# A change to a kernel

A Trainium2 kernel in Tile. Each change is traced through the code before it is run; then its result is given, and at the end why.

## The inputs

From the reference program:

~~~python
D_MODEL = 2048
BATCH = 1
SEQ = 1024
DEPTH = 1
ATT_HEAD_DIM = D_MODEL // 16
ATT_HEADS = 8
ATT_KV_HEADS = 2
ATT_WIDTH = ATT_HEADS * ATT_HEAD_DIM
ATT_KV_WIDTH = ATT_KV_HEADS * ATT_HEAD_DIM
WINDOW = 128
ATT_BLOCK = 128
ROPE_THETA = 10000.0
M_HEADS = 4
M_V_DIM = D_MODEL // 8
M_QK_DIM = M_V_DIM // 2
M_WIDTH = M_HEADS * M_V_DIM
M_QK_WIDTH = M_HEADS * M_QK_DIM
M_CHUNK = 64
MIX_WIDTH = ATT_WIDTH + M_WIDTH
IN_SIZES = (ATT_WIDTH, ATT_KV_WIDTH, ATT_KV_WIDTH, M_QK_WIDTH, M_QK_WIDTH, M_WIDTH, M_WIDTH, 4 * M_HEADS)
IN_WIDTH = ATT_WIDTH + 2 * ATT_KV_WIDTH + 2 * M_QK_WIDTH + 2 * M_WIDTH + 4 * M_HEADS
N_EXPERTS = 16
EXPERT_FF = D_MODEL // 2
CAPACITY_FACTOR = 2
EPS = 1e-6
kernel_name = "hymba_style_swa_mlstm_ec_moe_encoder"
_drawn_inputs = setup_inputs
def setup_inputs(seed: int = 0) -> dict:
    key = jax.random.key(seed)
    ks = jax.random.split(key, 16)
    f32 = jnp.float32
    nrm = lambda k, shape, scale: jax.random.normal(k, shape, f32) * scale
    f_bias = jnp.linspace(3.0, 6.0, M_HEADS, dtype=f32)
    gate_noise = nrm(ks[5], (DEPTH, 4, M_HEADS), 0.1)
    b_gates = gate_noise + jnp.stack([jnp.zeros((M_HEADS,), f32), jnp.zeros((M_HEADS,), f32), f_bias, f_bias])[None]
    return {
        "x": nrm(ks[0], (BATCH, SEQ, D_MODEL), 1.0),
        "c": nrm(ks[1], (BATCH, D_MODEL), 1.0),
        "w_ada": nrm(ks[2], (DEPTH, D_MODEL, 6 * D_MODEL), 0.5 * D_MODEL ** -0.5),
        "b_ada": nrm(ks[3], (DEPTH, 6 * D_MODEL), 0.01),
        "w_in": nrm(ks[4], (DEPTH, D_MODEL, IN_WIDTH), D_MODEL ** -0.5),
        "b_gates": b_gates,
        "q_gain": 1.0 + nrm(ks[6], (DEPTH, ATT_HEAD_DIM), 0.1),
        "k_gain": 1.0 + nrm(ks[7], (DEPTH, ATT_HEAD_DIM), 0.1),
        "sink": nrm(ks[8], (DEPTH, ATT_HEADS), 1.0),
        "m_gain": 1.0 + nrm(ks[9], (DEPTH, M_WIDTH), 0.1),
        "w_out": nrm(ks[10], (DEPTH, MIX_WIDTH, D_MODEL), MIX_WIDTH ** -0.5),
        "w_router": nrm(ks[11], (DEPTH, D_MODEL, N_EXPERTS), D_MODEL ** -0.5),
        "w_gate": nrm(ks[12], (DEPTH, N_EXPERTS, D_MODEL, EXPERT_FF), D_MODEL ** -0.5),
        "w_up": nrm(ks[13], (DEPTH, N_EXPERTS, D_MODEL, EXPERT_FF), D_MODEL ** -0.5),
        "w_down": nrm(ks[14], (DEPTH, N_EXPERTS, EXPERT_FF, D_MODEL), EXPERT_FF ** -0.5),
    }
def setup_inputs(seed=0):
    import zlib
    import numpy as np
    out = dict(_drawn_inputs(seed))
    spreads = {}
    factors = {'b_ada': 5.603, 'q_gain': 8.0, 'k_gain': 8.0, 'sink': 8.0, 'm_gain': 4.556}
    for name, (base, spread) in spreads.items():
        noise = np.random.default_rng([zlib.crc32(name.encode()), seed]).standard_normal(out[name].shape)
        drawn = base * np.exp(spread * noise) if base else spread * noise
        out[name] = __import__('jax').numpy.asarray(drawn.astype(out[name].dtype))
    for name, factor in factors.items():
        out[name] = (out[name] * factor).astype(out[name].dtype)
    return out
~~~

## The kernel

This version passes the check below. Parts that the changes do not touch are left out, as marked.

~~~python
import math
from contextlib import ExitStack, nullcontext
import numpy as np
import concourse.bass as bass
import concourse.tile as tile
from concourse import mybir
from concourse._compat import with_exitstack
F32 = mybir.dt.float32
F32R = mybir.dt.float32r
BF = mybir.dt.bfloat16
I32 = mybir.dt.int32
AF = mybir.ActivationFunctionType
OP = mybir.AluOpType
AX = mybir.AxisListType
PSUM = bass.MemoryType.PSUM
D = 2048
S = 1024
DH = 128
KT = D // 128
NT = S // 128
IN_W = 4624
AQ, AK, AV, MQ, MK, MV, MO, MG = 0, 1024, 1280, 1536, 2048, 2560, 3584, 4608
EPS = 1e-6
QSCALE = DH ** -0.5
BIG = 1e30
# ... lines 26 to 34 stand in the diff
PACE, PACEQ = 1.75, 0.5
YB = 5
NLO = 3
def _dram(nc, name, shape, dt=F32):
    return nc.dram_tensor(name, shape, dt, kind="Internal").ap()
def view(ap, offset, dims):
    return bass.AP(tensor=ap.tensor, offset=ap.offset + offset, ap=dims)
class Filler:
    def __init__(self):
        self.queue = []
    def add(self, gen):
        self.queue.append(gen)
    def step(self, n=1):
        while n and self.queue:
            try:
                next(self.queue[0])
                n -= 1
            except StopIteration:
                self.queue.pop(0)
    def drain(self):
        while self.queue:
            self.step()
@with_exitstack
def tile_kernel(ctx: ExitStack, tc: tile.TileContext, x, c, w_ada, b_ada, w_in, b_gates, q_gain, k_gain, sink,
                m_gain, w_out, w_router, w_gate, w_up, w_down, cosT, sinT, ident_in, near, after, out,
# ... lines 60 to 82 left out
    consts = ctx.enter_context(tc.tile_pool(name="consts", bufs=1))
# ... lines 84 to 89 left out
    def rsqrt(dst, src, tmp):
        nc.scalar.activation(tmp, src, AF.Ln)
        nc.scalar.activation(dst, tmp, AF.Exp, scale=-0.5)
        nc.vector.tensor_mul(tmp, dst, dst)
        nc.vector.tensor_mul(tmp, tmp, src)
        nc.vector.tensor_scalar(tmp, tmp, -0.5, 1.5, op0=OP.mult, op1=OP.add)
        nc.vector.tensor_mul(dst, dst, tmp)
    def bank(tag="s", pool=None, dt=F32):
        pool = pool or (psA if tag == "acc" else psB)
        return pool.tile([128, 512], dt, name=tag, tag=tag)
    ident = consts.tile([128, 128], F32, name="ident")
    nc.scalar.dma_start(ident, ident_in)
# ... lines 102 to 121 left out
    nc.scalar.activation(ce, craw, AF.Exp, scale=-1.0)
# ... lines 123 to 131 left out
    pt = bank("t")
    nc.tensor.transpose(pt[:, 0:108], rows, ident[0:108, 0:108])
    nc.vector.tensor_copy(cols, pt[:, 0:108])
    nc.vector.tensor_scalar(qg, cols[:, 96:98], QSCALE, None, op0=OP.mult)
    nc.vector.tensor_copy(kg, cols[:, 98:100])
    ada_fill, att_fill = Filler(), Filler()
# ... lines 138 to 142 left out
    def quad(slot, dt=F32R):
        pool = mx if slot < 5 else hpool
        return pool.tile([128, 4, S], dt, name=f"quad{slot}", tag=f"quad{slot}")
# ... lines 146 to 150 left out
    def ada_unit(pool, u, rows_at_once, eng, alu):
        acc = pool.tile([128, 512], F32, name="ada_acc", bufs=2 if pool is ae else 1)
        for j0 in range(0, 16, rows_at_once):
# ... lines 154 to 156 left out
            for j in range(rows_at_once):
                k = j0 + j
                if k == 0:
                    alu.tensor_scalar(acc, t[:, j], csil[:, 0:1], None, op0=OP.mult)
                else:
                    alu.scalar_tensor_tensor(acc, t[:, j], csil[:, k:k + 1], acc, op0=OP.mult, op1=OP.add)
            yield None
        yield acc
    def ada_col(pool, u, dst, bcol, plus, rows_at_once, eng, ps=None, alu=nc.vector):
        acc = None
        for acc in ada_unit(pool, u, rows_at_once, eng, alu):
            if acc is None:
                yield
        ps = bank("t") if ps is None else ps
# ... lines 171 to 174 left out
    def ada_row(pool, u, rows_at_once, eng):
        col = pool.tile([128, 4], F32, name="ada_c", bufs=2)
        yield from ada_col(pool, u, col, b_col[:, 4 * u:4 * u + 4], 0.0, rows_at_once, eng)
        ps = bank("t")
        nc.tensor.transpose(ps[0:4, 0:128], col, ident)
# ... lines 180 to 183 left out
    ae_cm = tc.tile_pool(name="adae", bufs=3, side="right")
    ae = ae_cm.__enter__()
    ps_scale = bank("s")
    with tc.tile_pool(name="xp", bufs=1, side="right") as xp:
        epsc = xp.tile([128, 1], F32, name="epsc")
        nc.vector.memset(epsc, EPS)
        def x_scale(i):
# ... lines 191 to 194 left out
            for q in range(2):
                sq = wp.tile([128, 1024], BF, name="ev", tag="ev", bufs=2)
                nc.scalar.activation(sq, xt[:, q * 1024:(q + 1) * 1024], AF.Square, accum_out=ss[:, q:q + 1])
            nc.vector.tensor_scalar(ss[:, 4:5], ss[:, 0:1], ss[:, 1:2], 1.0 / D, op0=OP.add, op1=OP.mult)
            nc.scalar.activation(ss[:, 2:3], ss[:, 4:5], AF.Ln, bias=epsc)
            nc.vector.tensor_scalar(ss[:, 1:2], ss[:, 4:5], EPS, None, op0=OP.add)
            nc.scalar.activation(ss[:, 2:3], ss[:, 2:3], AF.Exp, scale=-0.5)
            nc.vector.tensor_scalar(ss[:, 3:4], ss[:, 2:3], ss[:, 2:3], ss[:, 1:2], op0=OP.mult, op1=OP.mult)
            nc.vector.tensor_scalar(ss[:, 3:4], ss[:, 3:4], -0.5, 1.5, op0=OP.mult, op1=OP.add)
            nc.vector.tensor_scalar(dg, ident, ss[:, 2:3], ss[:, 3:4], op0=OP.mult, op1=OP.mult)
            return xt, dg
        ahead = [x_scale(i) for i in range(XL)]
        for i in range(NT):
# ... lines 208 to 210 left out
            for q in range(4):
                ps = bank(XB[(4 * i + q) % len(XB)])
# ... lines 213 to 217 left out
                nc.scalar.copy(dst, p3)
# ... lines 219 to 221 left out
    bp_cm = tc.tile_pool(name="bias", bufs=1)
# ... lines 223 to 225 left out
    def gate_prep(pool):
# ... lines 227 to 235 left out
        nc.scalar.activation(gf, gf, AF.Exp, scale=-1.0)
# ... lines 237 to 263 left out
        rt = t64("grt", 16).rearrange("p (a c) -> p a c", a=2)
        for d in range(2):
            nc.sync.dma_start(rt[32 * d:32 * d + 4], view(red_d, 32 * d, [[8, 4], [64, 2], [1, 8]]))
# ... lines 267 to 269 left out
        for i in range(8):
            nc.vector.scalar_tensor_tensor(mp[0:4, i + 1:i + 2], mp[0:4, i:i + 1], rt[0:4, 1, i:i + 1],
                                           rt[0:4, 0, i:i + 1], op0=OP.max, op1=OP.add)
            j = 7 - i
            nc.vector.scalar_tensor_tensor(mp[32:36, j:j + 1], mp[32:36, j + 1:j + 2], rt[32:36, 1, j:j + 1],
                                           rt[32:36, 0, j:j + 1], op0=OP.max, op1=OP.add)
# ... lines 276 to 283 left out
        nc.vector.tensor_scalar(mcol[:, 2:3], mcol[:, 1:2], -1.0, None, op0=OP.mult)
        nc.scalar.activation(mcol[:, 3:4], mcol[:, 0:1], AF.Exp, bias=mcol[:, 2:3])
        nc.sync.dma_start(al_d, mcol[:, 3:4])
        e = t64("gf")
        nc.scalar.activation(e, M, AF.Exp, bias=mcol[:, 0:1], scale=-1.0)
        nc.sync.dma_start(e_d, e)
        nc.vector.tensor_add(b, b, M)
        nc.scalar.activation(b, b, AF.Exp, scale=-1.0)
        es = t64("gi")
        nc.scalar.activation(es, a, AF.Exp, bias=mcol[:, 2:3])
        nc.sync.dma_start(alb, view(al_d, 0, [[0, 128], [1, 64]]))
        yield
        ps = bank("t")
        for i, t in enumerate((a, b, es)):
            nc.tensor.transpose(ps[:, i * 64:(i + 1) * 64], t, ident[0:64, 0:64])
# ... lines 299 to 302 left out
    def split(raw, kt, width, scale, perm=False):
        n = raw.shape[1]
        hi = wp.tile([128, n, width], F32R, name="w_hi", tag="w_hi")
        lo = wp.tile([128, n, width], F32R, name="w_lo", tag="w_lo")
        if scale is None:
            nc.scalar.copy(hi, raw)
            nc.vector.tensor_sub(lo, raw, hi)
            return hi, lo
        for j in range(n):
            k = kt + j
            s = scale[k // 4][:, k % 4:k % 4 + 1]
            r, h, l = raw[:, j, :width], hi[:, j], lo[:, j]
            parts = [(r, h, l)]
            if perm:
                parts = [(paired(r, x, False), paired(h, x, True), paired(l, x, True)) for x in range(2)]
            for r, h, l in parts:
                nc.scalar.mul(h, r, s)
                nc.vector.scalar_tensor_tensor(l, r, s, h, op0=OP.mult, op1=OP.subtract)
        return hi, lo
    def bias_step(accv, raw, kt):
        for j in range(raw.shape[1]):
            s = sh1[:, kt + j:kt + j + 1]
            if kt + j == 0:
                nc.vector.tensor_scalar(accv, raw[:, j], s, None, op0=OP.mult)
            else:
                nc.vector.scalar_tensor_tensor(accv, raw[:, j], s, accv, op0=OP.mult, op1=OP.add)
    def load_w(pool, col0, width, kt, n, name, bufs=None):
        raw = pool.tile([128, n, width], F32, name=name, tag=name, bufs=bufs)
        nc.sync.dma_start(raw, view(w_in, kt * 128 * IN_W + col0, [[IN_W, 128], [128 * IN_W, n], [1, width]]))
        return raw
    def bias_cols(accv, nsub, perm=False):
        if perm:
            acc0, accv = accv, bp.tile([128, 256], F32, name="accq", tag="accq", bufs=1)
            for x in range(2):
                nc.scalar.copy(paired(accv, x, True), paired(acc0, x, False))
        ps = bank("t")
# ... lines 339 to 342 left out
        nc.scalar.copy(col[:, 0:nsub], ps[:, 0:nsub])
        return col
    def mm3(ps, ah, al, bh, bl, start, stop):
        nc.tensor.matmul(ps, ah, bh, start=start, stop=False)
        nc.tensor.matmul(ps, ah, bl, start=False, stop=False)
        return nc.tensor.matmul(ps, al, bh, start=False, stop=stop)
# ... lines 349 to 351 left out
    def block_T(col0, evac, shifted=True, before=None, pace=PACE, perm=False):
# ... lines 353 to 356 left out
        for kk in range(8):
# ... lines 358 to 360 left out
            raw = load_w(wp, col0, 256, kt, 2, "w_raw", bufs=4)
# ... lines 362 to 365 left out
            hi, lo = split(raw, kt, nsub * 128, sc1p, perm)
# ... lines 367 to 380 left out
    def block_N(col0, dst):
        accv = accv_tile(512)
        brow = bp.tile([128, 512], F32, name="brow", tag="brow", bufs=1)
        for th in range(2):
            accs = [bank("acc") for _ in range(4)]
            for kt in range(KT):
                raw = load_w(wp, col0, 512, kt, 1, "w_raw", bufs=4)
                hi, lo = split(raw, kt, 512, sc1p)
# ... lines 389 to 421 left out
    with tc.tile_pool(name="early", bufs=1, side="right") as ep:
# ... lines 423 to 431 left out
        for g in range(4):
            gg, hi = graw[:, :, 4 * g:4 * g + 4], gw[:, :, 32 * g:32 * g + 4]
# ... lines 434 to 444 left out
    ada_fill.drain()
    ae_cm.__exit__(None, None, None)
    def with_shift(col0, width, base, evac, perm=False):
        nsub = max(width // 128, 1)
        accv = accv_tile(width)
        for kk in range(8):
            t = ap.tile([128, 2, 512], F32, name="ada_w")
            raw = t[:, :, 0:width]
# ... lines 453 to 520 left out
        nc.scalar.activation(ps, ps, AF.Identity, bias=col)
# ... lines 522 to 525 left out
        nc.scalar.activation(ps, ps, AF.Identity, bias=col)
# ... lines 527 to 534 left out
    with tc.tile_pool(name="rope", bufs=1, side="right") as rp:
# ... lines 536 to 550 left out
        att_fill.drain()
    at_cm = tc.tile_pool(name="att", bufs=2, side="right")
    at = at_cm.__enter__()
    def attention():
        for g in range(2):
# ... lines 556 to 559 left out
            for n in range(NT):
                lo, hi = max(n - 1, 0), min(n + 2, NT)
# ... lines 562 to 567 left out
                P = []
                for h in range(4):
                    ps = bank("s")
                    nc.tensor.matmul(ps[:, 0:nk], q[:, h], kT[:, lo * 128:hi * 128], start=True, stop=True)
                    p = at.tile([128, 384], F32, name="P", tag="P", bufs=4)
                    nc.vector.tensor_tensor_reduce(p[:, 0:nk], ps[:, 0:nk], maskA[:, m0:m0 + nk], 1.0,
                                                   sinkb[:, 4 * g + h:4 * g + h + 1], op0=OP.add, op1=OP.max,
                                                   accum_out=st[:, 0, h:h + 1])
                    P.append(p)
                    if h % 2:
# ... lines 578 to 581 left out
                        for e in (h - 1, h):
                            nc.scalar.activation(P[e][:, 0:nk], P[e][:, 0:nk], AF.Exp, bias=st[:, 1, e:e + 1],
                                                 accum_out=st[:, 3, e:e + 1])
# ... lines 585 to 609 left out
        def mk_evac(sub, half, ps, col, b=b):
# ... lines 611 to 613 left out
        def mq_evac(sub, half, ps, col, b=b):
# ... lines 615 to 624 left out
    for b in range(4):
        def mo_evac(sub, half, ps, col, b=b):
            o = ev_tile()
            last_sigmoid[0] = nc.scalar.activation(o, ps, AF.Sigmoid, bias=col)
            nc.scalar.dma_start(smo_d[2 * b + sub, :, half * 512:(half + 1) * 512], o)
        block_T(MO + 256 * b, mo_evac)
    att_fill.drain()
    ada_fill.drain()
    with tc.issue_after(last_sigmoid[0].ins):
# ... lines 634 to 641 left out
    work = quad(0, F32)
    g1b = work[:, 0:2].rearrange("p a b -> p (a b)")
    mxh4, mxl4 = zip(*[(quad(a), quad(b)) for a, b in ((1, 3), (2, 4))])
    def mix_tile(k, raw=None):
        whole = raw is None
        if whole:
            raw = work[:, 2 + k % 2]
            nc.sync.dma_start(raw, mix_d[k])
        h, l = (t[k % 8 // 4][:, k % 4] for t in (mxh4, mxl4))
        n = S if whole else 512
        for ts in [slice(i, i + n) for i in range(0, S, n)]:
            nc.scalar.copy(h[:, ts], raw[:, ts])
            nc.vector.tensor_sub(l[:, ts], raw[:, ts], h[:, ts])
        return h, l
    raw_load = [None]
    def out_block(tg, nb, mixes, k0, accs=None, tts=range(4)):
        if k0 == 0 and tg == 1:
            nc.sync.dma_start(g1b[:, nb * 512:(nb + 1) * 512], view(mod_d, nb * 512, [[0, 128], [1, 512]]))
        begin = accs is None
        accs = accs or [bank("acc") for _ in tts]
        for k in range(8):
            raw = wp.tile([128, 1, 512], F32, name="w_raw", tag="w_raw", bufs=4)
            raw_load[0] = nc.sync.dma_start(raw[:, 0], w_out[(k0 + k) * 128:(k0 + k + 1) * 128,
                                                             nb * 512:(nb + 1) * 512])
            nc.gpsimd.tensor_mul(raw[:, 0], raw[:, 0], g1b[:, nb * 512:(nb + 1) * 512])
            hi, lo = split(raw, k, 512, None)
            if mixes[k] is None:
                mixes[k] = mix_tile(k0 + k)
            h, l = mixes[k]
            for acc, tt in zip(accs, tts):
                ts = slice((tg * 4 + tt) * 128, (tg * 4 + tt + 1) * 128)
                mm3(acc, h[:, ts], l[:, ts], hi[:, 0], lo[:, 0], begin and k == 0, k == 7 and k0 + tg + nb > 0)
            yield
        yield accs
    def mlstm(ml):
        msk = ml.tile([128, 2, 128], F32, name="msk", tag="msk", bufs=1)
        nc.sync.dma_start(msk, after)
        for h in range(4):
# ... lines 680 to 697 left out
            for c in range(NT):
                cs = slice(c * 128, (c + 1) * 128)
                if c % 4 == 0:
                    pk = bank("s")
                pks = pk[:, (c % 4) * 128:(c % 4 + 1) * 128]
                nc.tensor.transpose(pks, kT[:, cs], ident)
                for d in range(2):
# ... lines 705 to 707 left out
                    nc.scalar.mul(ke[:, d, cs], pks, gcol[:, 2, r:r + 1])
                if c % 4 == 3:
                    hf = slice((c - 3) * 128, (c + 1) * 128)
                    for d in range(2):
                        nc.scalar.activation(E[:, d, hf], E[:, d, hf], AF.Exp, scale=-1.0)
                        nc.gpsimd.tensor_mul(qe[:, d, hf], qT[:, hf], qe[:, d, hf])
                    yield
            for i in range(NT - 1):
                for d in range(2):
# ... lines 717 to 719 left out
                    pu = bank("s" if d else "t")
# ... lines 721 to 723 left out
                    else:
                        nc.vector.scalar_tensor_tensor(C[:, d, n], C[:, d, c], alb[:, r:r + 1], pu[:, 0:257],
                                                       op0=OP.mult, op1=OP.add)
                yield
            for g in range(2):
                hf = slice(g * 512, (g + 1) * 512)
                pq = bank("s")
# ... lines 731 to 736 left out
            for c in range(NT):
                cs = slice(c * 128, (c + 1) * 128)
                pn = []
                for d in range(2):
                    p = bank("s" if d else "t")
# ... lines 742 to 749 left out
                nc.vector.scalar_tensor_tensor(st[:, 2:4, c], den, -1.0, den, op0=OP.mult, op1=OP.max)
# ... lines 751 to 753 left out
                nc.scalar.mul(t1, pn[0][:, 0:256], st[:, 2, c:c + 1])
                nc.vector.scalar_tensor_tensor(hs[:, c], pn[1][:, 0:256], st[:, 3, c:c + 1], t1,
                                               op0=OP.mult, op1=OP.add)
                nc.scalar.activation(t1, hs[:, c], AF.Square, scale=1.0 / 16.0, accum_out=st[:, 4, c:c + 1])
# ... lines 758 to 761 left out
            for c in range(0, NT, 2):
                pT = bank("t")
                for i in range(2):
                    nc.scalar.mul(hs[:, c + i], hs[:, c + i], st[:, 6, c + i:c + i + 1])
                    for v in range(2):
                        nc.tensor.transpose(pT[:, v * 256 + i * 128:v * 256 + (i + 1) * 128],
                                            hs[:, c + i, v * 128:(v + 1) * 128], ident)
                for v in range(2):
                    o = smo[:, v, c * 128:(c + 2) * 128]
                    nc.vector.scalar_tensor_tensor(o, pT[:, v * 256:(v + 1) * 256],
                                                   cols[:, 100 + 2 * h + v:101 + 2 * h + v], o,
                                                   op0=OP.mult, op1=OP.mult)
# ... lines 774 to 780 left out
    with tc.tile_pool(name="ml", bufs=1, side="right") as ml:
        m_fill = Filler()
        m_fill.add(mlstm(ml))
        for tg, nb in [(1, 0), (1, 1), (1, 2), (1, 3), (0, 1), (0, 2), (0, 3), (0, 0)]:
                accs = None
                for k, accs in enumerate(out_block(tg, nb, mixes, 0)):
                    if accs is None and (tg == 0 or nb or k > 1):
                        m_fill.step(5)
                if tg + nb == 0:
                    held = accs
                    break
                for tt in range(4):
                    o = ev_tile()
                    r = (tg * 4 + tt) * 128
                    nc.sync.dma_start(o, x[r:r + 128, nb * 512:(nb + 1) * 512])
                    nc.vector.tensor_add(o, accs[tt], o)
                    nc.scalar.dma_start(pa_d[r:r + 128, nb * 512:(nb + 1) * 512], o)
        m_fill.drain()
# ... lines 799 to 803 left out
    rt = ctx.enter_context(tc.tile_pool(name="route", bufs=1, side="right"))
    ew = ctx.enter_context(tc.tile_pool(name="ew", bufs=8, side="right"))
    chunks = []
    def load_chunk(pool, tag, eng):
# ... lines 808 to 813 left out
        raw = pool.tile([128, 2, 1024], F32, name=tag, tag=tag)
        eng.dma_start(raw, view(src, off + 2 * half * ld, [[4 * ld, 128], [ld, 2], [1, 1024]]))
        chunks.append(raw)
# ... lines 817 to 819 left out
    o3_cm = tc.tile_pool(name="o3", bufs=2, side="right")
    o3 = o3_cm.__enter__()
# ... lines 822 to 826 left out
    pt = bank("t")
    nc.tensor.transpose(pt[:, 0:32], rows2, ident[0:32, 0:32])
    mcols = o3.tile([128, 32], F32, name="mcols", bufs=1)
    nc.vector.tensor_copy(mcols, pt[:, 0:32])
    pr = rt.tile([128, KT, 16], F32, name="hits", tag="hits", bufs=2)
    nc.vector.tensor_mul(pr, wr, mcols[:, 0:16, None].to_broadcast([128, KT, 16]))
    prs = o3.tile([128, 16], F32, name="prs", bufs=1)
    nc.vector.tensor_reduce(prs, pr.rearrange("p k e -> p e k"), axis=AX.X, op=OP.add)
    pt = bank("t")
    nc.tensor.matmul(pt[:, 0:16], ones, prs, start=True, stop=True)
    lbias = o3.tile([128, 16], F32, name="lbias", bufs=1)
    nc.vector.tensor_copy(lbias, pt[:, 0:16])
    nc.vector.tensor_scalar(mcols[:, 16:32], mcols[:, 16:32], 1.0, None, op0=OP.add)
    nc.vector.tensor_mul(wr, wr, mcols[:, 16:32, None].to_broadcast([128, KT, 16]))
    wr2 = o3.tile([128, KT, 32], F32R, name="wr2", bufs=1)
    nc.scalar.copy(wr2[:, :, 0:16], wr)
    nc.vector.tensor_sub(wr2[:, :, 16:32], wr, wr2[:, :, 0:16])
    fold = o3.tile([32, 16], F32, name="fold", bufs=1)
    nc.vector.tensor_add(fold, ident[0:32, 0:16], ident[0:32, 16:32])
    lgT = o3.tile([32, 4, 128], F32, name="lgT", bufs=1)
    sh2x = rt.tile([128, 16], F32, name="sh2x")
    sc2x = rt.tile([128, 16], F32, name="sc2x")
    for t, q in ((sh2x, 1), (sc2x, 2)):
        nc.sync.dma_start(t.rearrange("p (c j) -> p c j", c=4), view(mod_d, q * D, [[4, 128], [512, 4], [1, 4]]))
    nc.vector.tensor_scalar(sc2x, sc2x, 1.0, None, op0=OP.add)
    g2b = rt.tile([128, D], F32, name="g2b")
    nc.sync.dma_start(g2b, view(mod_d, 3 * D, [[0, 128], [1, D]]))
    ssq = o3.tile([128, NT, 4], F32, name="ssq", bufs=1)
    rs = rt.tile([128, 4, NT], F32, name="rs")
    aff = rt.tile([128, NT, 16], F32, name="aff")
    place = rt.tile([128, NT, 2], BF, name="place")
    info = rt.tile([128, NT, 16, 6], BF, name="info")
    rem = o3.tile([128, 4, 16], F32, name="rem", bufs=1)
    rrem = o3.tile([128, 4], F32, name="rrem", bufs=1)
    rpart = o3.tile([128, 4, 3], BF, name="rpart", bufs=1)
    iot = rt.tile([128, 128], F32, name="iot")
    nc.gpsimd.iota(iot, pattern=[[1, 128]], base=0, channel_multiplier=0, allow_small_or_imprecise_dtypes=True)
    pcol = o3.tile([128, 1], F32, name="pcol", bufs=1)
# ... lines 865 to 868 left out
    before = rt.tile([128, 128], BF, name="before")
    nc.gpsimd.memset(before, 1.0)
    nc.gpsimd.affine_select(before, before, pattern=[[-1, 128]], compare_op=OP.is_gt, fill=0.0, base=0,
                            channel_multiplier=1)
    r_fill = Filler()
    def affinities(g):
        gs = slice(*GROUPS[g])
        n = gs.stop - gs.start
        nc.vector.tensor_reduce(rs[:, 0, gs], ssq[:, gs], axis=AX.X, op=OP.add)
        nc.vector.tensor_scalar(rs[:, 1, gs], rs[:, 0, gs], 1.0 / D, EPS, op0=OP.mult, op1=OP.add)
        rsqrt(rs[:, 2, gs], rs[:, 1, gs], rs[:, 3, gs])
        L = aff[:, gs]
        ps = bank("t")
        for i in range(n):
            nc.tensor.matmul(ps[:, i * 16:(i + 1) * 16], lgT[:, (gs.start + i) % 4], fold, start=True, stop=True)
        nc.vector.tensor_mul(L, ps[:, 0:n * 16].rearrange("p (t e) -> p t e", e=16),
                             rs[:, 2, gs, None].to_broadcast([128, n, 16]))
        nc.vector.tensor_add(L, L, lbias[:, None, :].to_broadcast([128, n, 16]))
        nc.vector.tensor_reduce(rs[:, 0, gs], L, axis=AX.X, op=OP.max)
        nc.vector.tensor_sub(L, L, rs[:, 0, gs, None].to_broadcast([128, n, 16]))
        nc.scalar.activation(L, L, AF.Exp)
        nc.vector.tensor_reduce(rs[:, 0, gs], L, axis=AX.X, op=OP.add)
        nc.vector.reciprocal(rs[:, 0, gs], rs[:, 0, gs])
        nc.vector.tensor_mul(L, L, rs[:, 0, gs, None].to_broadcast([128, n, 16]))
    def parts(g):
        gs = slice(*GROUPS[g])
        n = gs.stop - gs.start
        v, r = aff[:, gs], rs[:, 2, gs]
        rp, rm, rr = rpart[:, 0:n], rem[:, 0:n], rrem[:, 0:n]
        for i in range(3):
            nc.gpsimd.tensor_copy(info[:, gs, :, i], v)
            nc.gpsimd.tensor_copy(rp[:, :, i], r)
            nc.gpsimd.tensor_copy(info[:, gs, :, 3 + i], rp[:, :, i:i + 1].to_broadcast([128, n, 16]))
            if i < 2:
                nc.gpsimd.tensor_sub(rm, v, info[:, gs, :, i])
                nc.gpsimd.tensor_sub(rr, r, rp[:, :, i])
                v, r = rm, rr
    def spread(e, t0, t1):
        ps = bank("s")
        for i in range(t0, t1):
            nc.tensor.transpose(ps[:, (i - t0) * 128:(i - t0 + 1) * 128], aff[:, i, e:e + 1].to_broadcast([128, 128]),
                                ident)
        return ps
    def count(cnt, e, i, row, own, t0, t1, c):
        a = aff[:, i, e:e + 1]
        def add(part, op, c):
            hits = rt.tile([128, 512], BF, name="hits", bufs=2)
            nc.vector.tensor_scalar(hits[:, part], row[:, part], a, 0.0, op0=op, op1=OP.add,
                                    accum_out=cnt[:, i, c:c + 1])
        if not own:
            add(slice(0, (t1 - t0) * 128), OP.is_ge if i >= t1 else OP.is_gt, c)
            return
        k = (i - t0) * 128
        if k:
            add(slice(0, k), OP.is_ge, 0)
        add(slice(k, (t1 - t0) * 128), OP.is_gt, 1)
        hits = rt.tile([128, 512], BF, name="hits", bufs=2)
        nc.vector.scalar_tensor_tensor(hits[:, 0:128], row[:, k:k + 128], a, before, op0=OP.is_equal, op1=OP.mult,
                                       accum_out=cnt[:, i, 2:3])
    def rank(cnt, e, groups, g):
        t0, t1 = groups[g]
        for h in range(g + 1):
            row = spread(e, *groups[h])
            for i in range(0 if h == g else t0, t1):
# ... lines 933 to 963 stand in the diff
            nc.tensor.transpose(ps[:, b * 128:(b + 1) * 128], xr[:, b * 128:(b + 1) * 128], ident)
        xh = o3.tile([128, 512], F32R, name="xTh", bufs=XTB)
        xl = o3.tile([128, 512], F32R, name="xTl", bufs=XTL)
        nc.scalar.copy(xh, ps)
        nc.vector.tensor_sub(xl, ps, xh)
        sq = rt.tile([128, 512], BF, name="hits", bufs=2)
        nc.scalar.activation(sq, xr, AF.Square, accum_out=ssq[:, t, nb:nb + 1])
        yield
        pl = bank("t")
        for b in range(4):
            for i, xp in enumerate((xh, xl)):
                nc.tensor.matmul(pl[0:32, 0:128], wr2[:, nb * 4 + b], xp[:, b * 128:(b + 1) * 128],
                                 start=b + i == 0, stop=b + i == 4)
        if nb == 0:
            nc.vector.tensor_copy(lgT[:, t % 4], pl[0:32, 0:128])
        else:
            nc.vector.tensor_add(lgT[:, t % 4], lgT[:, t % 4], pl[0:32, 0:128])
        yield
    for tg, nb, tts in [(tg, nb, range(4)) for tg in range(2) for nb in range(4)][:-1] + [(1, 3, (0, 1)), (1, 3, (2, 3))]:
        ns = slice(nb * 512, (nb + 1) * 512)
        pre = []
        accs = None
        first_block, last = tg + nb == 0, tg == 1 and nb == 3
        for k, accs in enumerate(out_block(tg, nb, mixes, 8, held if first_block else None, tts)):
            r_fill.step(2)
            if len(chunks) < 8 and nb and k % 2:
                with tc.issue_after(raw_load[0].ins):
                    load_next()
# ... lines 992 to 999 stand in the diff
                pre.append(xr)
        if last:
            r_fill.drain()
        for xr, acc in zip(pre, accs):
# ... lines 1004 to 1017 stand in the diff
            xq = ev_tile()
            src = xr.rearrange("t (p j) -> t p j", j=4)
            (nc.gpsimd.tensor_copy if tts[0] == 2 else nc.scalar.copy)(xq.rearrange("t (j p) -> t p j", j=4), src)
            stored = nc.sync.dma_start(x1p_d[r, ns], xq)
        if not last:
# ... lines 1023 to 1031 stand in the diff
            parts(0)
    o3_cm.__exit__(None, None, None)
    mx_cm.__exit__(None, None, None)
    wp_cm.__exit__(None, None, None)
    mc_cm.__exit__(None, None, None)
    if upto <= 3:
        return
    tp = ctx.enter_context(tc.tile_pool(name="top", bufs=1, side="right"))
    tri = tp.tile([128, 128], BF, name="tri")
    nc.gpsimd.memset(tri, 1.0)
    nc.gpsimd.affine_select(tri, tri, pattern=[[1, 128]], compare_op=OP.is_ge, fill=0.0, base=0, channel_multiplier=-1)
    onb = tp.tile([128, 128], BF, name="onb")
    nc.gpsimd.memset(onb, 1.0)
    slot = tp.tile([128, NT, 16], F32, name="slot")
    ew2 = ctx.enter_context(tc.tile_pool(name="ew2", bufs=RING - 8))
    with tc.issue_after(stored.ins):
        for _ in range(4):
            load_next()
# ... lines 1050 to 1065 stand in the diff
        nc.vector.tensor_tensor(ge[:, 0:NT, 1], aff, tb, OP.is_equal)
        yield
        gx = tp.tile([128, NT + 1, 2, 16], BF, name="gx")
        nc.vector.memset(gx[:, 0], 0.0)
        for i in range(NT):
            nc.vector.tensor_add(gx[:, i + 1], gx[:, i], ge[:, i])
            if i == 3:
                yield
        pp = bank("t")
        ppv = pp[:, 0:288].rearrange("p (i a e) -> p i a e", a=2, e=16)
        nc.tensor.matmul(pp[:, 0:288], onb, gx.rearrange("p i a e -> p (i a e)"), start=True, stop=False)
        nc.tensor.matmul(pp[:, 0:256], tri, ge[:, 0:NT].rearrange("p i a e -> p (i a e)"), start=False, stop=True)
        yield
        rk = tp.tile([128, NT + 1, 2, 16], F32, name="rk")
        nc.vector.tensor_scalar(rk, ppv, -1000.0, None, op0=OP.add)
        cg = tp.tile([128, 16], F32, name="cg")
        nc.vector.tensor_copy(cg, ppv[:, NT, 0])
# ... lines 1083 to 1089 stand in the diff
        nc.vector.tensor_tensor(oh, iot[:, None, :].to_broadcast([128, NT, 128]),
                                slot[:, :, e:e + 1].to_broadcast([128, NT, 128]), OP.is_equal)
        pm = bank("t")
        for i in range(NT):
            nc.tensor.matmul(pm[:, 0:2], oh[:, i], place[:, i], start=i == 0, stop=i == NT - 1)
        mt = mo_p.tile([128, 12], F32, name="mt", bufs=3)
        nc.vector.tensor_copy(mt[:, 0:2], pm[:, 0:2])
        idx = mo_p.tile([128, 1], I32, name="idx", bufs=3)
        p["at"] = nc.vector.scalar_tensor_tensor(idx, mt[:, 0:1], 128.0, mt[:, 1:2], op0=OP.mult, op1=OP.add)
        xg = mo_p.tile([128, D], F32, name="xg")
        p["fetch"] = nc.gpsimd.indirect_dma_start(out=xg, out_offset=None, in_=x1p_d,
                                                  in_offset=bass.IndirectOffsetOnAxis(ap=idx[:, :1], axis=0))
        yield
        pv = bank("t")
        for i in range(NT):
# ... lines 1105 to 1111 stand in the diff
        p["xh"], p["xl"] = [], []
        for q in range(4):
            xh = mo_p.tile([128, 4, 128], F32R, name=f"xh{q}")
            xl = mo_p.tile([128, 4, 128], F32R, name=f"xl{q}")
            ps = bank("t")
            tmp = mo_p.tile([128, 512], F32, name="xtmp", bufs=2)
            with tc.issue_after(after.ins) if after else nullcontext():
                for b in range(4):
                    nc.tensor.transpose(ps[:, b * 128:(b + 1) * 128],
                                        p["xg"][:, (4 * q + b) * 128:(4 * q + b + 1) * 128], ident)
# ... lines 1122 to 1132 stand in the diff
    def chunk():
        for half in range(2):
            raw = chunks[todo[0]]
            todo[0] += 1
            for j in range(2):
                hi = mo_p.tile([128, 1024], F32R, name="ehi", bufs=4)
# ... lines 1139 to 1149 stand in the diff
        yt = mo_p.tile([128, D], F32, name="y")
        for w in range(2):
            acc = [bank("acc") for _ in range(2)]
            for cc in range(4):
                for j, hi, lo in chunk():
                    k = 4 * cc + j
                    for q in range(2):
                        qs = slice(q * 512, (q + 1) * 512)
                        p["last"] = mm3(acc[q], p["xh"][cc][:, j], p["xl"][cc][:, j], hi[:, qs], lo[:, qs],
                                        k == 0, k == KT - 1)
                    side.step()
            if w == 0:
                sg = [yt[:, q * 512:(q + 1) * 512] for q in range(2)]
# ... lines 1163 to 1170 left out
    def hidden_T(p):
        p["hh"], p["hl"] = [], []
        for q in range(2):
            ps = bank("s")
            for b in range(4):
                nc.tensor.transpose(ps[:, b * 128:(b + 1) * 128], p["hid"][q][:, b * 128:(b + 1) * 128], ident)
# ... lines 1177 to 1179 left out
            nc.scalar.copy(hh, p3)
# ... lines 1181 to 1184 left out
    def down(p, side):
        y = p["y"]
        for half in range(2):
            acc = [bank("s") for _ in range(2)]
            for cc in range(2):
                for j, hi, lo in chunk():
                    for q in range(2):
                        qs = slice(q * 512, (q + 1) * 512)
                        mm3(acc[q], p["hh"][cc][:, j], p["hl"][cc][:, j], hi[:, qs], lo[:, qs],
                            cc + j == 0, cc == 1 and j == 3)
                    side.step()
            for q in range(2):
                qs = slice(half * 1024 + q * 512, half * 1024 + (q + 1) * 512)
                nc.vector.scalar_tensor_tensor(y[:, qs], acc[q], p["mt"][:, 9:10], g2b[:, qs],
# ... lines 1199 to 1229 stand in the diff
        side.step()
        next(ht)
        side.step()
        next(ht)
        down(P[e], side)
        side.drain()
_INS = ["x", "c", "w_ada", "b_ada", "w_in", "b_gates", "q_gain", "k_gain", "sink", "m_gain", "w_out", "w_router",
        "w_gate", "w_up", "w_down"]
def _constants():
    f = np.float32
    power = (np.arange(0, DH, 2, dtype=f) / f(DH)).astype(np.float64)
    inv = f(1.0) / (10000.0 ** power).astype(f)
    ang = (np.arange(S, dtype=f)[:, None] * inv[None, :]).astype(f)
    cos, sin = np.cos(ang).astype(f).T, np.sin(ang).astype(f).T
# ... lines 1244 to 1246 left out
    after = np.stack([np.where(t >= s, 0.0, BIG), np.where(t <= s, 0.0, BIG)], 1).astype(f)
    return {
        "cosT": np.concatenate([cos, cos], 0), "sinT": np.concatenate([sin, sin], 0),
        "ident": np.eye(128, dtype=f), "near": near, "after": after,
# ... lines 1251 to 1260 left out
def kernel(**inputs):
    import concourse.bacc as _bacc
    from concourse.bass_utils import run_bass_kernel_spmd as _run
# ... lines 1264 to 1269 left out
~~~

## The check

Each version is built for the chip and then run in the instruction-level simulator with its race detector on. The run must end, and the outputs must be finite and agree with the reference within bounds. A version can fail by a data race, a semaphore race, a deadlock, NaN or inf, wrong values, a read of memory that it has not written, or a refusal by the build. The simulator fills memory that was never written with NaN and refuses most reads of bytes that still belong to an earlier tile. Tile gives a tile its slot at its first write; tiles of one tag take their slots in the order in which the code first writes them, while other ready work may be reordered; a deadlock over slots is found when the kernel is built.

## Change 1, to the kernel above

~~~diff
--- before.py
+++ after.py
@@ -26,9 +26,9 @@
 RING = 14
 RB = 1
 XTB = 2
-XTL = 1
-XRB = 4
-LATE = 3
+XTL = 2
+XRB = 2
+DIGITS = 12
 GROUPS = ((0, 4), (4, 6), (6, 8))
 XL = 2
 XB = ["acc", "acc", "t", "acc"]
@@ -933,31 +933,11 @@
                 own = groups[h][0] <= i < groups[h][1]
                 count(cnt, e, i, row, own, *groups[h], 3 + (h if i >= groups[h][1] else h - 1))
                 yield
-    cnt = [rt.tile([128, NT, 5], F32, name=f"cnt{e}") for e in range(2)]
-    for t in cnt:
-        nc.gpsimd.memset(t, 0.0)
+    cnt = rt.tile([128, NT, 5], F32, name="cnt")
+    nc.gpsimd.memset(cnt, 0.0)
     def run(gen):
         for _ in gen:
             pass
-    best = rt.tile([16, 128], F32, name="best")
-    pace = {"n": 0}
-    def largest(buf, paced=False):
-        for i in range(16):
-            with tc.issue_after(pace["lo"].ins) if paced else nullcontext():
-                nc.vector.max(best[:, 8 * i:8 * i + 8], buf)
-                if i < 15:
-                    nc.vector.match_replace(buf, best[:, 8 * i:8 * i + 8], buf, -1.0)
-            yield
-    def by_expert(g):
-        ps = bank("s")
-        for i in range(4):
-            nc.tensor.transpose(ps[0:16, i * 128:(i + 1) * 128], aff[:, 4 * g + i], ident)
-        return ps
-    def presort():
-        buf = o3.tile([16, 512], F32, name="affT", bufs=1)
-        nc.scalar.copy(buf, by_expert(0)[0:16])
-        yield
-        yield from largest(buf)
     def residual(t, nb, xr):
         ps = bank("s")
         for b in range(4):
@@ -992,8 +972,8 @@
             if 4 <= k < 4 + len(tts):
                 i = k - 4
                 r = (tg * 4 + tts[i]) * 128
-                if first_block:
-                    xr = work[:, 2 + i // 2, i % 2 * 512:(i % 2 + 1) * 512]
+                if first_block or i < 2:
+                    xr = work[:, 2 + (i // 2 if first_block else nb % 2), i % 2 * 512:(i % 2 + 1) * 512]
                 else:
                     xr = o3.tile([128, 512], F32, name="xr", bufs=XRB)
                 nc.sync.dma_start(xr, (x if first_block else pa_d)[r:r + 128, ns])
@@ -1004,14 +984,16 @@
             nc.vector.tensor_add(xr, acc, xr)
         res = [residual(tg * 4 + tt, nb, xr) for tt, xr in zip(tts, pre)]
         if last:
-            g = 1 if tts[0] == 0 else 2
             for i in (0, 1, 0, 1):
                 next(res[i])
-            affinities(g)
-            run(rank(cnt[0], 0, GROUPS, g))
-            if g == 1:
-                run(rank(cnt[1], 1, GROUPS, g))
-            parts(g)
+            if tts[0] == 0:
+                affinities(1)
+                parts(1)
+            else:
+                run(rank(cnt, 0, GROUPS, 1))
+                affinities(2)
+                run(rank(cnt, 0, GROUPS, 2))
+                parts(2)
         for tt, xr in zip(tts, pre):
             r = slice((tg * 4 + tt) * 128, (tg * 4 + tt + 1) * 128)
             nc.sync.dma_start(out[r, ns], xr)
@@ -1023,9 +1005,7 @@
             for r in res:
                 r_fill.add(r)
         if tg == 1 and nb == 0:
-            for e in range(2):
-                run(rank(cnt[e], e, GROUPS, 0))
-            r_fill.add(presort())
+            run(rank(cnt, 0, GROUPS, 0))
         if nb == 3 and tg == 0:
             r_fill.drain()
             affinities(0)
@@ -1050,16 +1030,47 @@
     mo_p = ctx.enter_context(tc.tile_pool(name="moe", bufs=1))
     todo = [0]
     def select(tp):
-        buf = tp.tile([16, 640], F32, name="affT")
+        same = tp.tile([128, 8, 16], F32, name="same")
+        nc.vector.tensor_reduce(same[:, 0], ident.rearrange("p (t e) -> p e t", e=16), axis=AX.X, op=OP.add)
+        nc.vector.tensor_copy(same[:, 1:8], same[:, 0:1].to_broadcast([128, 7, 16]))
+        same = same.rearrange("p t e -> p (t e)")
+        steps = [4 ** 3, 4 ** 2, 4, 1]
+        K = tp.tile([128, len(steps) + DIGITS, 3], F32, name="K")
+        for i in range(len(steps) + DIGITS):
+            for c in range(3):
+                f = 2.0 ** ((c + 1) * steps[i]) if i < len(steps) else (c + 1) * 4.0 ** -(i - len(steps) + 1)
+                nc.gpsimd.memset(K[:, i, c:c + 1], f)
+        yield
+        pt = bank("t")
+        buf = tp.tile([128, 128], F32, name="affT")
         with tc.issue_after(P[0]["at"].ins):
-            nc.vector.tensor_copy(buf[:, 512:640], best)
-        nc.scalar.copy(buf[:, 0:512], by_expert(1)[0:16])
-        yield
-        yield from largest(buf, True)
+            nc.tensor.transpose(pt[:, 0:128], aff.rearrange("p t e -> p (t e)"), ident)
+            nc.scalar.mul(buf, pt[:, 0:128], 2.0 ** 64)
+        pc = bank("s")
+        hits = tp.tile([128, 128], BF, name="hits2")
+        n = len(steps) + DIGITS
+        cand = tp.tile([128, n + 1, 4], F32, name="cand")
+        found = tp.tile([128, n, 3], F32, name="found")
+        nc.gpsimd.memset(cand[:, 0, 0:1], 2.0 ** -86)
+        for i in range(n):
+            T = cand[:, i, 0:1]
+            if i == len(steps):
+                nc.vector.tensor_scalar(K[:, i:], K[:, i:], T, None, op0=OP.mult)
+            nc.vector.tensor_scalar(cand[:, i, 1:4], K[:, i], T, None, op0=OP.mult if i < len(steps) else OP.add)
+            for c in range(3):
+                nc.vector.tensor_scalar(hits, buf, cand[:, i, c + 1:c + 2], 0.0, op0=OP.is_ge, op1=OP.add,
+                                        accum_out=found[:, i, c:c + 1])
+            ps = pc[:, 3 * i:3 * i + 3]
+            nc.tensor.matmul(ps, same, found[:, i], start=True, stop=True)
+            nc.vector.scalar_tensor_tensor(cand[:, i, 1:4], ps, 127.5, cand[:, i, 1:4], op0=OP.is_ge, op1=OP.mult)
+            nc.vector.tensor_reduce(cand[:, i + 1, 0:1], cand[:, i], axis=AX.X, op=OP.max)
+            yield
+        T = cand[:, n, 0:1]
+        nc.vector.scalar_tensor_tensor(cand[:, n, 1:2], T, 2.0 ** -86, T, op0=OP.is_gt, op1=OP.mult)
         pt = bank("t")
-        nc.tensor.transpose(pt[:, 0:16], best[:, 127:128].to_broadcast([16, 128]), ident[0:16, 0:16])
+        nc.tensor.transpose(pt[:, 0:16], cand[0:16, n, 1:2].to_broadcast([16, 128]), ident[0:16, 0:16])
         thr = tp.tile([128, 16], F32, name="thr")
-        nc.vector.tensor_copy(thr, pt[:, 0:16])
+        nc.scalar.mul(thr, pt[:, 0:16], 2.0 ** -64)
         tb = thr[:, None, :].to_broadcast([128, NT, 16])
         ge = tp.tile([128, NT + 1, 2, 16], BF, name="ge")
         nc.vector.tensor_tensor(ge[:, 0:NT, 0], aff, tb, OP.is_gt)
@@ -1083,7 +1094,7 @@
         nc.vector.tensor_add(rk[:, 0:NT, 1], rk[:, 0:NT, 1], cg[:, None, :].to_broadcast([128, NT, 16]))
         nc.vector.tensor_mul(rk[:, 0:NT], rk[:, 0:NT], ge[:, 0:NT])
         nc.vector.tensor_add(rk[:, 0:NT, 0], rk[:, 0:NT, 0], rk[:, 0:NT, 1])
-        nc.vector.tensor_scalar(slot[:, :, 2:16], rk[:, 0:NT, 0, 2:16], 999.0, None, op0=OP.add)
+        nc.vector.tensor_scalar(slot[:, :, 1:16], rk[:, 0:NT, 0, 1:16], 999.0, None, op0=OP.add)
         yield
     def prep(e, p):
         oh = mo_p.tile([128, NT, 128], BF, name="oh")
@@ -1105,7 +1116,11 @@
             nc.tensor.matmul(pv[:, 0:6], oh[:, i], info[:, i, e], start=i == 0, stop=i == NT - 1)
         nc.vector.tensor_reduce(mt[:, 9:11], pv[:, 0:6].rearrange("p (a b) -> p a b", a=2), axis=AX.X, op=OP.add)
         for q in range(4):
-            nc.scalar.mul(xg[:, q * 512:(q + 1) * 512], xg[:, q * 512:(q + 1) * 512], mt[:, 10:11])
+            xq = xg[:, q * 512:(q + 1) * 512]
+            if e == 0 and q % 2:
+                nc.vector.tensor_scalar(xq, xq, mt[:, 10:11], None, op0=OP.mult)
+            else:
+                nc.scalar.mul(xq, xq, mt[:, 10:11])
         p.update(mt=mt, idx=idx, xg=xg)
         yield
     def tokens_T(p, after=None):
@@ -1122,11 +1137,15 @@
             for b in range(4):
                 k = 4 * q + b
                 bs = slice(b * 128, (b + 1) * 128)
-                nc.scalar.activation(tmp[:, bs], ps[:, bs], AF.Identity, scale=sc2x[:, k:k + 1],
-                                     bias=sh2x[:, k:k + 1])
+                if after is None and b % 2:
+                    nc.vector.tensor_scalar(tmp[:, bs], ps[:, bs], sc2x[:, k:k + 1], sh2x[:, k:k + 1],
+                                            op0=OP.mult, op1=OP.add)
+                else:
+                    nc.scalar.activation(tmp[:, bs], ps[:, bs], AF.Identity, scale=sc2x[:, k:k + 1],
+                                         bias=sh2x[:, k:k + 1])
             t3 = tmp.rearrange("p (k n) -> p k n", k=4)
             nc.scalar.copy(xh, t3)
-            nc.vector.tensor_sub(xl, t3, xh)
+            p["made"] = nc.vector.tensor_sub(xl, t3, xh)
             p["xh"].append(xh)
             p["xl"].append(xl)
             yield
@@ -1139,11 +1158,8 @@
                 lo = mo_p.tile([128, 1024], F32R, name="elo", bufs=NLO)
                 nc.scalar.copy(hi, raw[:, j])
                 with tc.issue_after(P[0]["at"].ins) if todo[0] < 3 else nullcontext():
-                    pace["lo"] = nc.vector.tensor_sub(lo, raw[:, j], hi)
+                    nc.vector.tensor_sub(lo, raw[:, j], hi)
                 yield 2 * half + j, hi, lo
-                pace["n"] += 1
-                if pace["n"] % LATE == 0:
-                    late.step()
             load_next()
     def gate_up(p, side):
         accs = []
@@ -1199,31 +1215,22 @@
                                                op0=OP.mult, op1=OP.mult)
         nc.gpsimd.indirect_dma_start(out=out, out_offset=bass.IndirectOffsetOnAxis(ap=p["idx"][:, :1], axis=0),
                                      in_=y, in_offset=None, compute_op=OP.add)
-    def second():
-        with tc.issue_after(P[0]["at"].ins):
-            yield from rank(cnt[1], 1, GROUPS, 2)
-        nc.vector.tensor_reduce(slot[:, :, 1], cnt[1], axis=AX.X, op=OP.add)
     P = [{} for _ in range(16)]
-    first, side, late = Filler(), Filler(), Filler()
-    nc.vector.tensor_reduce(slot[:, :, 0], cnt[0], axis=AX.X, op=OP.add)
+    first, side = Filler(), Filler()
+    nc.vector.tensor_reduce(slot[:, :, 0], cnt, axis=AX.X, op=OP.add)
     first.add(prep(0, P[0]))
     first.drain()
     with tc.issue_after(P[0]["fetch"].ins):
         while len(chunks) < RING:
             load_next(nc.gpsimd)
-    side.add(second())
     first.add(tokens_T(P[0]))
     first.drain()
-    side.add(prep(1, P[1]))
-    late.add(select(tp))
-    late.add(prep(2, P[2]))
+    side.add(select(tp))
     for e in range(16):
-        if 1 < e < 15:
+        if e < 15:
             side.add(prep(e + 1, P[e + 1]))
         gate_up(P[e], side)
-        if e:
-            late.drain()
-            side.drain()
+        side.drain()
         if e + 1 < 16:
             side.add(tokens_T(P[e + 1], P[e]["last"]))
         ht = hidden_T(P[e])
~~~

### Trace

1. The diff, in order.
- Constants: `XTL` 1→2, `XRB` 4→2, `LATE` removed, `DIGITS = 12` added.
- `cnt` becomes one tile. `best`, `pace`, `largest`, `by_expert` and `presort` are removed.
- Residual input: outside the first block, `xr` comes from `work[:, 2 + nb % 2, ...]` for `i < 2` and otherwise from the pool tag `xr`.
- Last blocks: `rank` is run for expert 0 only, partly moved into the second half-block.
- `select`: a four-way search with new tiles `same`, `K`, `cand`, `found`, `hits2`, a [128,128] `affT`, a bank `s` held as `pc`, and `thr` scaled by 2^-64.
- `slot` columns 1..15 now come from `select`.
- `prep` and `tokens_T`: some work moves to VectorE.
- `chunk` loses its pacing; `second` and `late` go; `side` holds `select` first, then `prep(1)`.

2. Residual tiles. Can a load reach an `xr` slot whose earlier reader is emitted later? Four residuals yield twice each, and `r_fill.step(2)` runs before the loads at each `k`. Eight yields are consumed by k = 3, and the first new load is at k = 4. The store and `xq` copy of the previous block stand in its own loop, before that. Two pooled tiles, for i = 2 and 3, are therefore enough. In (1,3,(0,1)) and (1,3,(2,3)) both `xr` are in `work[:, 3]`. The first half's `next(res[i])` calls and stores precede the second half's loads in code order, so Tile orders them as ordinary overwrites.

3. `work[:, 2:4]` is also the staging of `mix_tile`. Its use is `raw = work[:, 2 + k % 2]`, and the same tile is tracked, so a clash would be a wait and not a race. The `first_block` path uses both rows in the same manner.

4. Ranks. Group 0 is ranked after (1,0); groups 1 and 2 in the last half-block. `affinities(1)` precedes `rank(cnt, 0, GROUPS, 1)`, and `affinities(2)` precedes group 2. `cnt` is cleared by `nc.gpsimd.memset(cnt, 0.0)` before any add. `slot[:, :, 0]` is reduced from `cnt` before `prep(0)`.

5. Removed names. `pace`, `late` and `LATE` have no printed use left. `P[0]["at"]` is assigned in `prep(0)`, drained before `select` is first stepped. `prep(1)` follows `select` in `side`, which is a queue, so `slot` column 1 is written before its read.

6. Bank `s` held as `pc`. Does another `bank("s")` rotate into it while it is in use? In e = 0, `gate_up` takes `acc` banks and makes 2·4·4 = 32 side steps. `side.drain()` stands before `hidden_T`, the next user of `s`. Within `pc`, columns 3i..3i+2 reach 48 of 512. Each step's matmul uses `start=True` and is read before the next. Clearing bits leaves data, so this holds.

7. `same`. The reduction of `ident` viewed as `p e t` gives `same[p, e] = 1` when p % 16 = e; it is copied to eight blocks. The matmul `same`ᵀ·`found` therefore totals an expert's eight partitions and hands the total to each of them. `buf` has partition t·16+e, which fits. Reading `ps` with one PSUM input is legal on VectorE.

8. The values in `K`, by hand. `steps = [4 ** 3, 4 ** 2, 4, 1]` = 64, 16, 4, 1. For i < 4, `f = 2.0 ** ((c + 1) * steps[i])`.
- i = 0: 2^64, 2^128, 2^192.
- i = 1: 2^16, 2^32, 2^48.
- i = 4: 1/4, 2/4, 3/4; i = 15: multiples of 4^-12.
`K` is `F32`, whose largest finite value is just under 2^128. Question: are the products meant to be in range? The start 2^-86 gives 2^-22, 2^42 and 2^106, all representable, but the factors 2^128 and 2^192 are not. The memset therefore stores inf in `K[:, 0, 1]` and `K[:, 0, 2]`.

9. First trip, i = 0. T = 2^-86. `cand[:, 0, 1:4]` = T·K = 2^-22, inf, inf. The count `buf >= inf` is 0, so `found` is 128-ish per row at best for c = 0 and 0 for the other two. Then `scalar_tensor_tensor(cand[:, i, 1:4], ps, 127.5, cand[:, i, 1:4], op0=OP.is_ge, op1=OP.mult)` computes 0·inf = NaN in two columns. `tensor_reduce(... op=OP.max)` takes them into `cand[:, 1, 0:1]`. If max passes NaN on, T is NaN from then on.

10. Could a max that drops NaN save it? T becomes 2^-22. Later steps add at most 48 + 12 + 3 to the exponent: 2^41; the digits add less than one more doubling, so T stays under 2^42. Scaled back by 2^-64 this is under 2^-22. A 128th-largest affinity for 16 experts over 1024 tokens is typically near 2^-4 to 2^-3. More than 128 tokens would pass, so the slots come out wrong. Only a memset that clamped to the largest finite fp32 would save it: T·that is about 2^42. The Trainium skill does not say that a memset clamps, and ordinary fp32 conversion gives inf.

11. The rest, briefly. `cand[:, n, 1:2]` is written before its transpose. `K[:, i:]` is scaled in place by T once, at i = 4. In `prep`, `nc.vector.tensor_scalar` on `xg` and in `tokens_T` from PSUM with [P,1] scalars are both legal. `sc2x`, `sh2x` and `mt` are written earlier.

12. Weighing. Pools, banks and ordering close on the lines above. The overflow in step 8 is met on every schedule, at the first search step of `select`: inf in `K` and `cand`, then NaN by 0·inf. Wrong thresholds would be the later symptom if NaN were swallowed, and a refusal of the constant by the build is the lesser alternative. The forecast is NaN or inf.

Verdict before the run: it produces NaN or inf (chance of passing: 6 in 100).

### Result

The version produced NaN or inf.

~~~text
NonfiniteError: K_14026 has 256 nonfinite elements, 66.66666666666666%
~~~

## Trying a fix

Step 8 found it: `K[:, 0, 1]` and `K[:, 0, 2]` hold 2^128 and 2^192, inf in `F32`. The message's 256 nonfinite elements are those two columns on 128 partitions, 66.67% of the 384 read as `K[:, 0]`. Capping the exponent at 127 keeps every reachable threshold.

~~~diff
--- before.py
+++ after.py
@@ -1039,5 +1039,5 @@
         for i in range(len(steps) + DIGITS):
             for c in range(3):
-                f = 2.0 ** ((c + 1) * steps[i]) if i < len(steps) else (c + 1) * 4.0 ** -(i - len(steps) + 1)
+                f = 2.0 ** min((c + 1) * steps[i], 127) if i < len(steps) else (c + 1) * 4.0 ** -(i - len(steps) + 1)
                 nc.gpsimd.memset(K[:, i, c:c + 1], f)
         yield
~~~

The first candidates become 2^-22, 2^41 and 2^41, all finite. From 2^-22 the remaining steps add up to 63 exponents and so reach 2^41, which leaves no gap below the scaled maximum of 2^64; the duplicate is harmless under max. Later products stay below 2^105. No tile grows. The remaining risk is a second fault in space, bank use or the moved ranks, hidden so far by the first. Chance of passing: 83 in 100.

The patched version passed the check.

The run confirms that the cap removes the inf and that the outputs agree; the patched version was not run on a chip. It cures the fault: the two stored factors are now finite. The only thing given up is one distinct candidate on the first trip, where 2^41 stands twice; no overlap or part of the change goes. The other rows of `K` need no mending.

## Why change 1 failed

The deciding rule is the range of fp32, the dtype that the code gives `K`: the largest finite value lies just under 2^128, and a table entry has to fit even where it is only a multiplier. Before the change no such table existed: `largest` took the threshold with `max` and `match_replace`.

The reader that tripped is the first `tensor_scalar(cand[:, i, 1:4], K[:, i], T, ...)`, the only instruction that reads `K[:, 0]`, before any 0·inf.

A chip whose memset stores inf too would be harmed as well, by the code's arithmetic: the 0 that `OP.is_ge` gives, times inf, is NaN, and a max that dropped NaN would still hold T under 2^42, below 2^-22 after unscaling. No chip run shows it.

The trace in hindsight. Steps 8 and 12 decided it: the factors out of range in an `F32` tile, and NaN or inf as the forecast.

The result settles the doubt in steps 10 and 12: in the simulator the memset neither clamped nor was refused, and inf was stored. It leaves open whether max passes NaN on, since the stop came at `K`, before the 0·inf of step 9. Step 10's remark on clamping points towards the repair: the patch's finite factor of 2^127 leaves the search able to reach every threshold.

Step 10's typical affinity, "near 2^-4 to 2^-3", is an estimate. Step 6 rests partly on left-out lines of `gate_up`. The patched version keeps the bank, pool and ordering choices of steps 2 to 7, and they passed there.

To carry over. When a change stores computed constants in a tile, check every entry against the range of the tile's dtype, not only the products it is meant to form.
